# A change to a kernel

A Trainium2 kernel in raw Bass. Each change is traced through the code before it is run; then its result is given, and at the end why.

## The inputs

From the reference program:

~~~python
D_MODEL = 1024
BATCH = 1
SEQ = 1024
DEPTH = 1
DEC_BATCH = 8
DEC_SEQ = 4
PAST_LEN = 1024
PAGE_SIZE = 128
N_HEADS = 8
HEAD_DIM = 64
KV_HEADS = 4
ATT_WIDTH = N_HEADS * HEAD_DIM
IDX_HEADS = 8
IDX_DIM = 64
TOPK_MAX = 256
Q_BLOCK = 128
HG_HEADS = 4
HG_KDIM = 128
HG_VDIM = 128
HG_KWIDTH = HG_HEADS * HG_KDIM
HG_VWIDTH = HG_HEADS * HG_VDIM
HG_CHUNK = 64
D_FF = 2816
ROPE_THETA = 10000.0
NORM_EPS = 1e-6
_SEGMENTS = (ATT_WIDTH, KV_HEADS * HEAD_DIM, KV_HEADS * HEAD_DIM,
             IDX_HEADS * IDX_DIM, IDX_DIM, IDX_HEADS,
             HG_KWIDTH, HG_KWIDTH, HG_VWIDTH, HG_VWIDTH,
             D_MODEL, D_MODEL)
IN_COLS = sum(_SEGMENTS)
kernel_name = 'hybrid_dsa_hgrn2_macaron_step'
F32 = jnp.float32
~~~

The reference program's inputs, by name, type and shape:

~~~text
x_prompt: float32 [1, 1024, 1024]
x_sample: float32 [8, 4, 1024]
cache_k: float32 [1, 80, 128, 4, 64]
cache_v: float32 [1, 80, 128, 4, 64]
cache_idx_k: float32 [1, 80, 128, 64]
state_hgrn: float32 [1, 8, 4, 128, 128]
page_table: int32 [8, 8]
hg_lower_bound: float32 [2, 512]
ffn1_norm: float32 [1, 1024]
ffn1_w_gate: float32 [1, 1024, 2816]
ffn1_w_up: float32 [1, 1024, 2816]
ffn1_w_down: float32 [1, 2816, 1024]
mix_norm: float32 [1, 1024]
w_in: float32 [1, 1024, 5704]
q_norm: float32 [1, 64]
k_norm: float32 [1, 64]
hg_norm: float32 [1, 128]
w_branch_attn: float32 [1, 512, 1024]
w_branch_hgrn: float32 [1, 512, 1024]
w_out: float32 [1, 1024, 1024]
ffn2_norm: float32 [1, 1024]
ffn2_w_gate: float32 [1, 1024, 2816]
ffn2_w_up: float32 [1, 1024, 2816]
ffn2_w_down: float32 [1, 2816, 1024]
~~~

## The kernel

This version passes the check below. Parts that the changes do not touch are left out, as marked.

~~~python
import math
from contextlib import ExitStack
import numpy as np
import concourse.bass as bass
from concourse import mybir
from concourse.bass import DynSlice
F32 = mybir.dt.float32
F32R = mybir.dt.float32r
I32 = mybir.dt.int32
ACT = mybir.ActivationFunctionType
ALU = mybir.AluOpType
AX = mybir.AxisListType
P = 128
# ... lines 14 to 16 left out
TILES = SEQ // P
TT = TILES + 1
DB, DT = 8, 4
NS = DB * DT
T = SEQ + NS
# ... lines 22 to 31 left out
class Scope:
# ... lines 33 to 49 left out
    def ps(self, name, shape, dt=F32):
        return self.stack.enter_context(self.nc.psum_tensor(f"{self.tag}_{name}", shape, dt))
# ... lines 52 to 64 left out
def feed_forward(nc, tag, xT, hhi, hlo, gain, w_gate, w_up, w_down, ident, ones, x_in=None, gain_row=None, next_gain=None,
# ... lines 66 to 69 left out
    with Scope(nc, tag) as s:
# ... lines 71 to 129 left out
        def _(sp):
# ... lines 131 to 140 left out
            if x_in is not None:
# ... lines 142 to 148 left out
                sp.dma_start(ident[:, :], constants).then_inc(ident_in, 16)
# ... lines 150 to 205 left out
        def _(act):
# ... lines 207 to 218 left out
            def keep_x_low(n):
                act.wait_ge(x_turned, 2 * n + 1)
                nc.scalar.activation(xT[:, 0:HALF, tokens(n)], dn[:, 0, :].rearrange("p (a b) -> p a b", b=P)[:, :, 0:width(n)],
                                     ACT.Copy).then_inc(x_low_kept, 1)
            def keep_y_hi(n):
                for h in range(2):
                    act.wait_ge(y_turned, 2 * n + h + 1)
                    nc.scalar.activation(hhi[:, h * HALF:(h + 1) * HALF, tokens(n)], dn[:, 2 + h, :].rearrange(
                        "p (a b) -> p a b", b=P)[:, :, 0:width(n)], ACT.Copy).then_inc(y_hi_kept, 1)
# ... lines 228 to 243 left out
            def h_hi(e):
# ... lines 245 to 247 left out
                for h in range(2):
                    act.wait_ge(scaled, 2 * (e - E0) + h + 1)
                    k = slice(h * HALF, (h + 1) * HALF)
                    nc.scalar.activation(hhi[:, k, cols(c)], full[:, k, 0:size(c)], ACT.Copy).then_inc(h_hi_done, 1)
            def hi(i, u):
# ... lines 253 to 258 left out
                nc.scalar.activation(whi[:, u, :], raw[:, u % RAW, :], ACT.Copy).then_inc(w_hi_done, 1)
# ... lines 260 to 346 left out
        def _(dve):
# ... lines 348 to 437 left out
            def add_down(i, j):
# ... lines 439 to 441 left out
                nc.vector.scalar_tensor_tensor(x, dn[:, j % 4, 0:size(c)], 0.5, x, ALU.mult, ALU.add).then_inc(down_added, 1)
# ... lines 443 to 669 left out
def token_projections(nc, hhi, hlo, w_in, q_gain, k_gain, cos, sin, ident, qT_d, kT_d, qiT_d, kiT_d, wi_d, hv_d,
# ... lines 671 to 674 left out
    with Scope(nc, "tok") as s:
# ... lines 676 to 700 left out
        turn_done, kept_done = s.sem("turn_done"), s.sem("kept_done")
# ... lines 702 to 720 left out
        def _(sp):
# ... lines 722 to 736 left out
            for m in range(M):
# ... lines 738 to 764 left out
                if n == TT - 1 and turns(m):
                    sp.wait_ge(kept_done, count(turns, m + 1))
# ... lines 767 to 783 left out
        def _(pe):
            def turn(m):
# ... lines 786 to 788 left out
                if x >= 2:
                    pe.wait_ge(kept_done, x - 1)
# ... lines 791 to 794 left out
            for m in range(M):
# ... lines 796 to 802 left out
                for k in range(KD):
                    ps = proj[:, m % 4, 0:w]
# ... lines 805 to 812 left out
        def _(act):
            def hi(c):
# ... lines 815 to 818 left out
                nc.scalar.activation(whi[:, c % 2, :, 0:w], raw[:, c % 2, :, 0:w], ACT.Copy).then_inc(w_hi_done, 1)
            def keep(m):
# ... lines 821 to 833 left out
                nc.scalar.activation(dst, src, ACT.Copy).then_inc(kept_done, 1)
            hi(0)
            hi(1)
            for m in range(M):
# ... lines 838 to 842 left out
                nc.scalar.activation(taken[:, m % 4, 0:w], proj[:, m % 4, 0:w], ACT.Copy).then_inc(take_done, 1)
# ... lines 844 to 854 left out
        def _(dve):
# ... lines 856 to 871 left out
            for m in range(M):
# ... lines 873 to 908 left out
                else:
# ... lines 910 to 916 left out
                    nc.vector.tensor_tensor(o, a, b, ALU.add).then_inc(out_done, 1)
SLABS = TILES - 2 + 1
# ... lines 919 to 922 left out
SW = PAST + DT
# ... lines 924 to 932 left out
def index_scores(nc, scores, qiT_d, kiT_d, wi_d, pages, pages_in, same_token, new_floor, ident):
    with Scope(nc, "idx") as s:
# ... lines 935 to 1069 left out
        def split_hi(t):
# ... lines 1071 to 1073 left out
            nc.scalar.activation(q_both[:, t % 2, :, :], q_raw[:, :, :], ACT.Copy).then_inc(q_hi_done, 1)
        @block.scalar
        def _(act):
            act.wait_ge(kiT_in, 16)
            nc.scalar.activation(k_hi[:, :], k_raw, ACT.Copy).then_inc(k_hi_done, 1)
            act.wait_ge(spread_done, 1)
            nc.scalar.activation(wide_hi[:, :], wide, ACT.Copy).then_inc(wide_hi_done, 1)
            for b in range(DB):
                for x in range(2):
# ... lines 1083 to 1086 left out
                    nc.scalar.activation(past_hi[0:HD, b % 2, cols], turned[0:HD, x, :], ACT.Copy).then_inc(past_hi_done, 1)
# ... lines 1088 to 1153 left out
def select_keys_and_project(nc, scores, masks, hhi, hlo, w_in, feat_d, table, pages, pages_in, cache_k):
    with Scope(nc, "sel") as s:
# ... lines 1156 to 1173 left out
        proj_done, proj_read, kept_done = s.sem("proj_done"), s.sem("proj_read"), s.sem("kept_done")
# ... lines 1175 to 1181 left out
        def sections(engine, body, peel_last=False):
# ... lines 1183 to 1216 left out
        def _(pe):
            def body(n, i, pair, first):
                for u in range(2):
                    pe.wait_ge(w_lo_done, 2 * pair + u + 1)
                    for c in range(NCH):
# ... lines 1222 to 1224 left out
                        for k in range(KD):
                            w = slice(k * P, (k + 1) * P)
# ... lines 1227 to 1231 left out
        def _(act):
            def hi(u, pair):
                act.wait_ge(w_loaded[u], 16 * pair + 16)
                nc.scalar.activation(whi[:, u, :], raw[:, u, :], ACT.Copy).then_inc(w_hi_done, 1)
            def body(n, i, pair, first, last=False):
                kind, _, _, at = SECTIONS[n]
                for u in range(2):
# ... lines 1239 to 1241 left out
                    for c in range(NCH):
                        cols, w_c = slice(CHUNK[c][0], CHUNK[c][0] + CHUNK[c][1]), CHUNK[c][1]
                        act.wait_ge(proj_done, 6 * pair + 3 * u + c + 1)
                        if kind == "forget":
                            nc.scalar.activation(stage[:, u, 1, cols], proj[:, u, c, 0:w_c], ACT.Sigmoid, scale=-1.0
                                                 ).then_inc(kept_done, 1)
# ... lines 1248 to 1254 left out
                    if kind == "forget":
                        act.wait_ge(kept_done, 6 * i + 3 * u + 3)
# ... lines 1257 to 1264 left out
        def _(dve):
            steps = [0]
            def count_all(r):
                for x in range(SLABS):
# ... lines 1269 to 1272 left out
                    nc.vector.tensor_scalar(flags[:, 0:n], scores[:, x, 0:n], thr[:, x:x + 1].bitcast(F32), None,
                                            ALU.is_ge, ALU.add, accum_out=count[:, x:x + 1]).then_inc(passes, 1)
# ... lines 1275 to 1284 left out
            done(nc.vector.tensor_scalar(flip[:, :], count[:, :], TOPK - 0.5, -1.0, ALU.is_ge, ALU.add))
# ... lines 1286 to 1298 left out
            for x in range(SLABS):
                n = slab_width(x)
                sc, t = scores[:, x, 0:n], thr[:, x:x + 1].bitcast(F32)
                done(nc.vector.tensor_scalar(over[:, 0:n], sc, t, None, ALU.is_gt, ALU.add, accum_out=count[:, x:x + 1]))
                done(nc.vector.tensor_scalar(count[:, x:x + 1], count[:, x:x + 1], -1.0, float(TOPK), ALU.mult, ALU.add))
                done(nc.vector.tensor_scalar(equal[:, 0:n], sc, t, None, ALU.is_equal))
                done(nc.vector.tensor_tensor_scan(rank[:, 0:n], equal[:, 0:n], equal[:, 0:n], 0.0, ALU.add, ALU.max))
                done(nc.vector.scalar_tensor_tensor(equal[:, 0:n], rank[:, 0:n], count[:, x:x + 1], equal[:, 0:n],
                                                    ALU.is_le, ALU.mult))
                done(nc.vector.scalar_tensor_tensor(over[:, 0:n], equal[:, 0:n], -1.0, over[:, 0:n], ALU.add, ALU.add))
                done(nc.vector.tensor_scalar(masks[:, x, 0:n], over[:, 0:n], -MASKED, None, ALU.mult))
def attention(nc, mixed_d, masks, pages, first_pages_in, table, qT_d, kT_d, v_prompt, v_sample, cache_k, cache_v, causal, own,
              ident, values_in):
    SP_PAGES = 5
    FIRST = 3
    with Scope(nc, "att") as s:
# ... lines 1315 to 1342 left out
        big = s.ps("big", [P, 6 * 512])
        turned = s.ps("turned", [P, 2, 512])
# ... lines 1345 to 1446 left out
        def _(pe):
            def turn(b):
# ... lines 1449 to 1452 left out
                for f in range(4):
# ... lines 1454 to 1456 left out
                    for g in range(4):
                        last = nc.tensor.transpose(turned[:, x, g * PS:(g + 1) * PS],
                                                   pages[:, PAGES * (b % SLOTS) + 4 * x + g, f // 2 * P:(f // 2 + 1) * P], ident[:, :])
# ... lines 1460 to 1463 left out
            for b in range(DB):
# ... lines 1465 to 1468 left out
                for G in range(2):
                    for g in range(2):
                        r = slice(g * HD, (g + 1) * HD)
# ... lines 1472 to 1479 left out
            for f in range(4):
# ... lines 1481 to 1483 left out
                for g in range(4):
                    last = nc.tensor.transpose(turned[:, x, g * P:(g + 1) * P],
                                               probs[:, G, (4 * x + g) * PS:(4 * x + g + 1) * PS], ident[:, :])
# ... lines 1487 to 1489 left out
            for G in range(2):
                last = nc.tensor.transpose(big[0:NS, 512 + G * P:512 + (G + 1) * P],
                                           new_probs[:, G, :, :].rearrange("p b j -> p (b j)"), ident[:, :])
# ... lines 1493 to 1495 left out
            for G in range(2):
                for g in range(2):
                    r = slice(g * HD, (g + 1) * HD)
# ... lines 1499 to 1503 left out
            def mix_pages(b):
                pe.wait_ge(pages_in[b % SLOTS], 16 * (PAGES * (DB // SLOTS - 1) + SP_PAGES * (b // SLOTS + 1)))
                pe.wait_ge(values_in[b % SLOTS], 16 * (PAGES - SP_PAGES) * (b // SLOTS + 1))
                for G in range(2):
                    for g in range(2):
                        r = slice(g * HD, (g + 1) * HD)
# ... lines 1510 to 1532 left out
            def turn_probs(a):
                t, h = steps[a]
                pe.wait_ge(exp_done, a + 1)
                for x in range(1 if t < 4 else 2):
# ... lines 1537 to 1540 left out
                    for j in range(4 * x, min(4 * x + 4, t + 1)):
                        last = nc.tensor.transpose(turned[:, x, (j - 4 * x) * P:(j - 4 * x + 1) * P],
                                                   probs[:, a % 3, j * P:(j + 1) * P], ident[:, :])
# ... lines 1544 to 1555 left out
            def turn_out(t):
# ... lines 1557 to 1561 left out
                for n in range(4):
                    last = nc.tensor.transpose(back_ps[:, n * P:(n + 1) * P], heads[:, n * P:(n + 1) * P], ident[:, :])
# ... lines 1564 to 1577 left out
        def _(act):
            act.wait_ge(spread_done, 1)
            for b in range(DB):
                for G in range(2):
# ... lines 1582 to 1584 left out
                    nc.scalar.activation(past[:, b % 2, G, 512:1024], turned[:, 1, :], ACT.Copy).then_inc(high_kept, 1)
# ... lines 1586 to 1590 left out
            for G in range(2):
                act.wait_ge(page_turned, 4 * DB + 2 * G + 2)
                nc.scalar.activation(s_probsT[:, G, 4:8, :].rearrange("p a b -> p (a b)"), turned[:, 1, :], ACT.Copy
                                     ).then_inc(high_kept, 1)
            act.wait_ge(s_new, 2)
            for a in range(len(steps) + 5):
# ... lines 1597 to 1608 left out
                if 2 <= a <= len(steps) + 1 and steps[a - 2][0] >= 4:
# ... lines 1610 to 1612 left out
                    nc.scalar.activation(probsT[:, a % 2, 4:t + 1, :],
                                         turned[:, 1, 0:(t - 3) * P].rearrange("p (a b) -> p a b", b=P), ACT.Copy
                                         ).then_inc(high_ready, 1)
                if a == FIRST + DB:
                    act.wait_ge(s_out, DB)
                    for G in range(2):
                        nc.scalar.activation(new_out[:, 2 * G:2 * G + 2, :],
                                             s_out_ps[:, G, :].rearrange("p (r t) -> p r t", t=NS), ACT.Copy
                                             ).then_inc(s_kept, 1)
                if a >= 12 and (a - 4) % HEADS == 0:
# ... lines 1623 to 1626 left out
                    nc.scalar.activation(tile_out[:, t % 2, :, :], back_ps.rearrange("p (a b) -> p a b", b=P), ACT.Copy
                                         ).then_inc(out_kept, 1)
        @block.vector
        def _(dve):
# ... lines 1631 to 1642 left out
            for G in range(2):
                nc.vector.tensor_tensor_reduce(logits[:, G, :], masks[:, SLABS - 1, :], big[:, 1536 * G:1536 * G + SW], 1.0,
                                               FLOOR, ALU.add, ALU.max, top[:, G:G + 1]).then_inc(s_logits, 1)
# ... lines 1646 to 1665 left out
            for a in range(len(steps) + 5):
# ... lines 1667 to 1681 left out
                if a < len(steps):
# ... lines 1683 to 1689 left out
                    m = masks[:, t - 2, 0:n] if t >= 2 else causal_sb[:, (1 - t) * P:2 * P]
                    nc.vector.tensor_tensor_reduce(logits[:, a % 2, 0:n], m, big[:, a % 2 * 1024:a % 2 * 1024 + n], 1.0,
                                                   FLOOR, ALU.add, ALU.max, top[:, a % 2:a % 2 + 1]).then_inc(masked, 1)
# ... lines 1693 to 1704 left out
LEVELS = [64, 32, 16, 8, 4, 2, 1]
NL = len(LEVELS) + 1
UW = SEQ // 2 + NS
def recurrence(nc, mixed_d, feat_d, hv_d, state_in, state_prompt, state_sample, bound, hg_gain, resets, level_masks, owner,
               ident, ones, xT, x_d, x_in, w_raw, load_first):
    with Scope(nc, "hg") as s:
# ... lines 1711 to 1714 left out
        kd = s.sb("kd", [P, T])
        kk = s.sb("kk", [P, T])
        tiny = s.sb("tiny", [P, 1])
        decay = s.sb("decay", [P, NL, UW])
        qL = s.sb("qL", [P, NL, T])
        kL = s.sb("kL", [P, NL, T])
        hv = s.sb("hv", [P, TT, P])
        st = s.sb("st", [P, DB, P])
        gate = s.sb("gate", [P, T])
        kept = s.sb("kept", [P, NL, P])
        attn = s.sb("attn", [P, 2, P])
        kdT = s.sb("kdT", [P, 2, P])
        S = s.sb("S", [P, 2, P])
        own_v = s.sb("own_v", [NS, DB, P])
        new_st = s.sb("new_st", [P, DB, P])
        oT = s.sb("oT", [P, T])
# ... lines 1731 to 1736 left out
        masks = s.sb("masks", [P, NL, P])
        own = s.sb("own", [NS, DB])
        lb_in = s.sb("lb_in", [P, 2, HG])
        lb = s.sb("lb", [P, HG])
        omlb = s.sb("omlb", [P, HG])
        lmax = s.sb("lmax", [P, HG])
# ... lines 1743 to 1753 stand in the diff
        f_loaded, k_loaded, q_loaded, hv_loaded, gate_loaded = (two("f_loaded"), two("k_loaded"), two("q_loaded"),
                                                                two("hv_loaded"), two("gate_loaded"))
        st_loaded, bound_in, reset_in, masks_in, gain_in, own_in = (s.sem("st_loaded"), s.sem("bound_in"), s.sem("reset_in"),
                                                                     s.sem("masks_in"), s.sem("gain_in"), s.sem("own_in"))
# ... lines 1758 to 1762 left out
        pairs_done, kept_done, attn_done = s.sem("pairs_done"), s.sem("kept_done"), s.sem("attn_done")
        folded, zeroed = s.sem("folded"), s.sem("zeroed")
        kd_turned, kdT_ready, o_done, o_kept = s.sem("kd_turned"), s.sem("kdT_ready"), s.sem("o_done"), s.sem("o_kept")
        st_done, S_ready = s.sem("st_done"), s.sem("S_ready")
        own_ready, new_done, new_scaled, new_ready, new_stored = (s.sem("own_ready"), s.sem("new_done"), s.sem("new_scaled"),
                                                                  s.sem("new_ready"), s.sem("new_stored"))
# ... lines 1769 to 1773 left out
        UNITS = 2 * HG
        CHUNKS_OF = (range(0, TILES // 2), range(TILES // 2, TT))
        COLS = (slice(0, SEQ // 2), slice(SEQ // 2, T))
        WIDTH = (SEQ // 2, T - SEQ // 2)
        def wait(engine, sem, value):
            if not isinstance(value, int) or value > 0:
                engine.wait_ge(sem, value)
        def chunks_through(h, u):
            return TT * h + CHUNKS_OF[u][-1] + 1
        def heads(engine, unit):
            def both(h, first=False, last=False):
                unit(h, 0, (h, 1), None if first else (h - 1, 1))
                unit(h, 1, None if last else (h + 1, 0), (h, 0))
            both(0, first=True)
# ... lines 1788 to 1790 left out
        def tile(n):
            return slice(n * P, (n + 1) * P) if n < TILES else slice(SEQ, T)
# ... lines 1793 to 1795 left out
        def span(n, u):
            lo = COLS[u].start
            return slice(lo, COLS[u].stop if LEVELS[n - 1] <= 2 else lo + SEQ // 2)
        def within(n, u):
            return slice(0, span(n, u).stop - span(n, u).start)
        @block.sync
        def _(sp):
            sp.dma_start(lb_in[:, :, :], bound).then_inc(bound_in, 16)
            def feat(b, h, u, dst, sem):
                sp.dma_start(dst[:, COLS[u]], feat_d[DynSlice(b + h, 1)][:, :, COLS[u]].rearrange("a p t -> (a p) t")
                             ).then_inc(sem[u], 16)
            def load_f(h, u):
                wait(sp, G_ready, 2 * h + u - 1)
                feat(8, h, u, f, f_loaded)
            def load(h, u):
                wait(sp, pairs_done, chunks_through(h - 1, u))
                feat(12, h, u, kL[:, NL - 1, :], k_loaded)
                feat(0, h, u, qL[:, NL - 1, :], q_loaded)
                wait(sp, o_done, chunks_through(h - 1, u))
                lo = u * TILES // 2
                sp.dma_start(hv[:, lo:lo + TILES // 2, :],
                             hv_d[lo * P:lo * P + SEQ // 2, DynSlice(P * h, P)].rearrange("(n p) v -> p n v", p=P)
                             ).then_inc(hv_loaded[u], 16)
                if u == 1:
                    sp.dma_start(hv[0:NS, TILES, :], hv_d[SEQ:T, DynSlice(P * h, P)]).then_inc(hv_loaded[u], 16)
# ... lines 1821 to 1835 left out
            sp.dma_start(masks[:, :, :], level_masks).then_inc(masks_in, 16)
# ... lines 1837 to 1841 left out
            def unit(h, u, after, before):
# ... lines 1843 to 1850 left out
                if u == 1:
                    sp.wait_ge(S_ready, TILES * h + TILES)
                    sp.dma_start(state_prompt[DynSlice(h, 1)].rearrange("a k v -> (a k) v"), S[:, 1, :]
                                 ).then_inc(S_stored, 16)
                    sp.wait_ge(new_ready, h + 1)
                    sp.dma_start(state_sample[DynSlice(h, 1)].rearrange("a k b v -> (a k) b v"), new_st[:, :, :]
# ... lines 1857 to 1866 left out
        def _(pool):
# ... lines 1868 to 1887 left out
            for n in range(1, NL):
                for u in range(2):
                    zero = nc.gpsimd.memset(half(kL[:, n - 1, span(n, u)], n, 1), 0.0)
# ... lines 1891 to 1897 left out
        def _(act):
# ... lines 1899 to 1902 left out
            def logs(h, u):
                U = 2 * h + u
                act.wait_ge(k_loaded[u], 16 * h + 16)
                nc.scalar.activation(kL[:, NL - 1, COLS[u]], kL[:, NL - 1, COLS[u]], ACT.Copy,
                                     scale=omlb[:, DynSlice(h, 1)]).then_inc(k_ready, 1)
                act.wait_ge(k_ready, U + 1)
                nc.scalar.activation(kk[:, COLS[u]], kL[:, NL - 1, COLS[u]], ACT.Ln, bias=tiny[:, 0:1]).then_inc(kk_logged, 1)
                act.wait_ge(f_ready, U + 1)
                nc.scalar.activation(f[:, COLS[u]], f[:, COLS[u]], ACT.Ln).then_inc(log_ready, 1)
            def total_decay(h, u):
                U = 2 * h + u
                act.wait_ge(G_ready, U + 1)
                wait(act, S_ready, TILES * (h - 1) + TILES // 2 * (u + 1))
# ... lines 1916 to 1919 left out
            def decays(h, u, passes):
                U = 2 * h + u
                lo = COLS[u].start
                for n in passes:
                    act.wait_ge(dist_ready, (NL - 1) * U + max(n, 1))
                    if n == 0:
                        wait(act, kd_turned, chunks_through(h - 1, u))
                        if u == 1:
                            e = kd[:, SEQ:T]
                            nc.scalar.activation(e, e, ACT.Exp)
                        for c in range(TILES // 2):
                            end = lo + (c + 1) * P
                            e = nc.scalar.activation(kd[:, end - P:end], kk[:, end - P:end], ACT.Exp, bias=G[:, end - 1:end])
                    elif n == 1:
                        wait(act, pairs_done, chunks_through(h - 1, u))
                        wait(act, qL_ready, (NL - 1) * (U - 1) + 1)
                        for c in range(TILES // 2):
                            at, x = c * P, lo + c * P
                            nc.scalar.activation(kL[:, 0, x:x + HD], kk[:, x:x + HD], ACT.Exp, bias=G[:, x + HD - 1:x + HD])
                            e = nc.scalar.activation(decay[:, 1, at + HD:at + P], G[:, x + HD:x + P], ACT.Exp,
                                                     bias=middle[:, u, c:c + 1])
                    else:
                        k = half(kL[:, n - 1, span(n, u)], n, 0)
# ... lines 1943 to 1946 left out
            def square(h, u):
                V, w = 2 * h + u, WIDTH[u]
                act.wait_ge(o_kept, chunks_through(h, u))
                wait(act, root_ready, V)
                nc.scalar.activation(sq[:, 0:w], oT[:, COLS[u]], ACT.Square).then_inc(squared, 1)
# ... lines 1952 to 1958 left out
            def keep_kd(h, n):
                w = P if n < TILES else NS
                act.wait_ge(kd_turned, TT * h + n + 1)
                if n >= 2:
                    act.wait_ge(st_done, TILES * h + n - 1)
# ... lines 1964 to 1970 stand in the diff
                nc.scalar.activation(oT[:, tile(n)], o_ps[:, n % 2, 0:w], ACT.Copy).then_inc(o_kept, 1)
            def unit(h, u, after, before):
                if before:
                    square(*before)
                keep_kd(h, CHUNKS_OF[u][0])
                for j, n in enumerate(CHUNKS_OF[u]):
                    if n != CHUNKS_OF[u][-1]:
                        keep_kd(h, n + 1)
# ... lines 1979 to 1995 left out
            decays(0, 0, range(1, NL))
# ... lines 1997 to 2000 left out
        def _(dve):
            nc.vector.memset(tiny[:, :], 1.0e-37).then_inc(tiny_set, 1)
            for n in range(1, NL):
                for u in range(2):
                    zero = nc.vector.memset(half(qL[:, n - 1, span(n, u)], n, 0), 0.0)
# ... lines 2006 to 2012 left out
            nc.vector.tensor_tensor(lsum[:, :], lexp[:, 0, :], lexp[:, 1, :], ALU.add).then_inc(bound_step, 1)
# ... lines 2014 to 2018 left out
            nc.vector.tensor_scalar(omlb[:, :], lb[:, :], -1.0, 1.0, ALU.mult, ALU.add).then_inc(bound_ready, 1)
            dve.wait_ge(bound_ready, 2)
            def forget(h, u):
                dve.wait_ge(f_loaded[u], 16 * h + 16)
                nc.vector.tensor_scalar(f[:, COLS[u]], f[:, COLS[u]], omlb[:, DynSlice(h, 1)], lb[:, DynSlice(h, 1)],
                                        ALU.mult, ALU.add).then_inc(f_ready, 1)
            def scan(h, u):
# ... lines 2026 to 2028 left out
                wait(dve, decay_ready, NL * (U - 1))
                dve.wait_ge(reset_in, 16)
                nc.vector.tensor_tensor_scan(G[:, COLS[u]], reset[:, COLS[u]], f[:, COLS[u]], 0.0, ALU.mult, ALU.add
                                             ).then_inc(G_ready, 1)
                dve.wait_ge(q_loaded[u], 16 * h + 16)
                q = qL[:, NL - 1, COLS[u]]
                nc.vector.tensor_scalar(q, q, float(P) ** -0.5, None, ALU.mult).then_inc(q_ready, 1)
                dve.wait_ge(G_ready, U + 1)
            def distances(h, u, passes):
                U = 2 * h + u
                lo = COLS[u].start
                for n in passes:
                    if n == 0:
# ... lines 2042 to 2045 left out
                        if u:
                            wait(dve, kd_turned, chunks_through(h - 1, u))
                            ends = G[:, SEQ:T].rearrange("p (n b) -> p n b", b=DT)[:, :, DT - 1:DT]
                            nc.vector.tensor_tensor(kd[:, SEQ:T].rearrange("p (n b) -> p n b", b=DT),
                                                    kk[:, SEQ:T].rearrange("p (n b) -> p n b", b=DT),
                                                    ends.broadcast_to([P, DB, DT]), ALU.add)
                        starts = G[:, lo:lo + SEQ // 2].rearrange("p (c t) -> p c t", t=P)[:, :, HD - 1]
                        last = nc.vector.tensor_scalar(middle[:, u, :], starts, -1.0, None, ALU.mult)
                    else:
# ... lines 2055 to 2058 left out
                        wait(dve, qL_ready, (NL - 1) * (U - 1) + n)
                        nc.vector.tensor_tensor(half(decay[:, n, within(n, u)], n, 1), half(G[:, x], n, 1), at, ALU.subtract)
                        last = nc.vector.tensor_tensor(half(kL[:, n - 1, x], n, 0), half(kk[:, x], n, 0), at, ALU.add)
                    last.then_inc(dist_ready, 1)
            def carried_queries(h, u):
# ... lines 2064 to 2066 left out
                wait(dve, o_done, chunks_through(h - 1, u))
                nc.vector.tensor_tensor(q_in[:, COLS[u]], qL[:, NL - 1, COLS[u]], eG[:, COLS[u]], ALU.mult
                                        ).then_inc(q_in_ready, 1)
            def queries(h, u, passes):
                U = 2 * h + u
                for n in passes:
                    dve.wait_ge(decay_ready, NL * U + n + 1)
                    nc.vector.tensor_tensor(half(qL[:, n - 1, span(n, u)], n, 1), half(qL[:, NL - 1, span(n, u)], n, 1),
                                            half(decay[:, n, within(n, u)], n, 1), ALU.mult
                                            ).then_inc(qL_ready, 1)
            def chunk(h, n):
                w = P if n < TILES else NS
                lv = 0 if n < TILES else NL - 3
# ... lines 2080 to 2086 stand in the diff
                if n < TILES:
                    nc.vector.tensor_tensor(kept[:, 0:4, :], kept[:, 0:4, :], kept[:, 4:8, :], ALU.add).then_inc(folded, 1)
                    dve.wait_ge(folded, F + 1)
                    nc.vector.tensor_tensor(kept[:, 0:2, :], kept[:, 0:2, :], kept[:, 2:4, :], ALU.add).then_inc(folded, 1)
                    dve.wait_ge(folded, F + 2)
                    wait(dve, o_done, TT * h + max(n - 1, 0))
                    nc.vector.tensor_tensor(attn[:, n % 2, :], kept[:, 0, :], kept[:, 1, :], ALU.add).then_inc(attn_done, 1)
                else:
                    wait(dve, o_done, TT * h + max(n - 1, 0))
                    nc.vector.tensor_reduce(attn[0:w, n % 2, 0:w], kept[0:w, lv:NL, 0:w].rearrange("p l t -> p t l"), AX.X,
                                            ALU.add).then_inc(attn_done, 1)
                if n < TILES:
                    dve.wait_ge(st_done, TILES * h + n + 1)
                    wait(dve, S_ready, TILES * h + n)
                    wait(dve, o_done, TT * h + n)
                    if n == 1:
# ... lines 2103 to 2111 stand in the diff
                wait(dve, new_done, h)
                nc.vector.tensor_tensor(own_v[:, :, :], hv[0:NS, TILES:TT, :].broadcast_to([NS, DB, P]),
                                        own[:, :].unsqueeze(2).broadcast_to([NS, DB, P]), ALU.mult).then_inc(own_ready, 1)
                dve.wait_ge(st_loaded, 16 * h + 16)
                wait(dve, new_stored, 16 * h)
                wait(dve, new_ready, h)
                ends = eG[:, SEQ:T].rearrange("p (b j) -> p b j", j=DT)[:, :, DT - 1:DT]
                nc.vector.tensor_tensor(new_st[:, :, :], st[:, :, :], ends.broadcast_to([P, DB, P]), ALU.mult
                                        ).then_inc(new_scaled, 1)
# ... lines 2121 to 2127 stand in the diff
                wait(dve, multiplied, 2 * V)
                if u == 0:
                    v, total = var[:, 0:w], sum_ps[:, 0, 0:w]
                else:
                    v, total = var[:, 0:w].rearrange("p (c t) -> p c t", c=2), sum_ps[:, :, 0:w // 2]
                nc.vector.tensor_scalar(v, total, 1.0 / P, EPS, ALU.mult, ALU.add).then_inc(var_ready, 1)
            def factor(h, u):
                V, w = 2 * h + u, WIDTH[u]
                dve.wait_ge(multiplied, 2 * V + 2)
                nc.vector.tensor_scalar(tmp[:, 0:w], tmp[:, 0:w], -0.5, 1.5, ALU.mult, ALU.add).then_inc(factor_ready, 1)
            def norm(h, u):
# ... lines 2139 to 2142 left out
                nc.vector.scalar_tensor_tensor(rec[:, COLS[u]], oT[:, COLS[u]], gain[:, 0:1], root[:, 0:w], ALU.mult,
                                               ALU.mult).then_inc(normed, 1)
            def unit(h, u, after, before):
                for j, n in enumerate(CHUNKS_OF[u]):
# ... lines 2147 to 2160 left out
                    if after and j == 3:
                        distances(*after, (6, 7))
                        queries(*after, range(3, NL))
# ... lines 2164 to 2171 left out
            distances(0, 0, (0, *range(2, NL)))
            carried_queries(0, 0)
            queries(0, 0, range(1, NL))
            heads(dve, unit)
            variance(HG - 1, 1)
            factor(HG - 1, 1)
            norm(HG - 1, 1)
        @block.tensor
        def _(pe):
# ... lines 2181 to 2208 stand in the diff
                    last.then_inc(new_done, 1)
            def outputs(h, n):
                w = P if n < TILES else NS
                pe.wait_ge(attn_done, TT * h + n + 1)
                wait(pe, o_kept, TT * h + max(n - 1, 0))
                o = o_ps[:, n % 2, :]
                last = nc.tensor.matmul(o[:, 0:w], hv[0:w, n, :], attn[0:w, n % 2, 0:w], start=True, stop=(n == 0))
                if 0 < n < TILES:
                    pe.wait_ge(S_ready, TILES * h + n)
                    last = nc.tensor.matmul(o[:, 0:w], S[:, (n + 1) % 2, :], q_in[:, tile(n)], start=False, stop=True)
                if n == TILES:
                    pe.wait_ge(st_loaded, 16 * h + 16)
                    for b in range(DB):
# ... lines 2222 to 2232 left out
            def unit(h, u, after, before):
                U = 2 * h + u
                pe.wait_ge(zeroed, 2)
                pe.wait_ge(qL_ready, (NL - 1) * (U + 1))
                pe.wait_ge(decay_ready, NL * (U + 1))
                pe.wait_ge(q_in_ready, U + 1)
                pe.wait_ge(hv_loaded[u], 16 * (u + 1) * (h + 1))
                first, end = CHUNKS_OF[u][0], CHUNKS_OF[u][-1]
# ... lines 2241 to 2243 left out
                for n in CHUNKS_OF[u]:
# ... lines 2245 to 2263 left out
def merge(nc, xT, x_in, mixed_d, feat_d, w_attn, w_hgrn, w_out, raw, w_loaded):
    RING = 3
    with Scope(nc, "merge") as s:
# ... lines 2267 to 2274 left out
        both = s.sb("both", [P, 2, CH])
        ps = s.ps("ps", [P, 2, 2, 512])
        out_ps = s.ps("out_ps", [P, 4, 512])
# ... lines 2278 to 2290 left out
        def pairs(engine, body):
# ... lines 2292 to 2325 left out
        def _(pool):
# ... lines 2327 to 2336 left out
            pairs(pool, body)
        @block.scalar
        def _(act):
            def hi(u):
                nc.scalar.activation(whi[:, u, :], raw[:, u, :], ACT.Copy).then_inc(w_hi_done, 1)
            for n, (c, j) in enumerate(parts):
                act.wait_ge(branch_in[n % RING], 16 * (n // RING) + 16)
                nc.scalar.activation(part_of(bhi, c, j), branch[:, n % RING, :, :], ACT.Copy).then_inc(b_hi_done, 1)
# ... lines 2345 to 2362 left out
        def _(dve):
# ... lines 2364 to 2366 left out
            def gate(i, u, c, first):
# ... lines 2368 to 2371 left out
                for m in range(2):
                    g = gates[:, y % 2, m, :]
                    nc.vector.tensor_tensor(g, g, ps[:, y % 2, m, 0:CH], ALU.mult).then_inc(mult_done, 1)
                dve.wait_ge(mult_done, 2 * e + 2)
                nc.vector.tensor_tensor(both[:, y % 2, :], gates[:, y % 2, 0, :], gates[:, y % 2, 1, :], ALU.add
# ... lines 2377 to 2383 left out
            def add(i, u, c):
# ... lines 2385 to 2387 left out
                nc.vector.tensor_tensor(x, x, out_ps[:, y % 3, 0:CH], ALU.add).then_inc(out_added, 1)
# ... lines 2389 to 2414 left out
            with dve.Fori(0, 3) as i:
                for u in range(2):
                    for c in range(NCH):
                        add(i, u, c)
                    lo(u, i + 5)
            for u in range(2):
                for c in range(NCH):
                    add(3, u, c)
        @block.tensor
        def _(pe):
            def body(kind, i, pair, first):
                for u in range(2):
                    pe.wait_ge(w_lo_done, 2 * pair + u + 1)
                    for c in range(NCH):
                        y = 3 * u + c
                        cols = slice(c * CH, (c + 1) * CH)
                        if kind == 0:
                            if not (first and y < 2):
                                pe.wait_ge(gated, 12 * i + 2 * y - 2)
                            for m in range(2):
                                for k in range(4):
                                    if first and u == 0 and k % 2 == 0:
                                        pe.wait_ge(b_lo_done, 4 * c + 2 * m + k // 2 + 1)
                                    w = slice((4 * m + k) * P, (4 * m + k + 1) * P)
                                    last = split_product(nc, ps[:, y % 2, m, 0:CH], whi[:, u, w], wlo[:, u, w],
                                                         bhi[:, 4 * m + k, cols], blo[:, 4 * m + k, cols], k == 0, k == 3)
                            last.then_inc(ps_done, 1)
                        else:
# ... lines 2443 to 2446 left out
                            for k in range(KD):
                                w = slice(k * P, (k + 1) * P)
# ... lines 2449 to 2460 left out
def build(nc, a, o):
    scratch = {name: nc.dram_tensor(f"scratch_{name}", shape, F32).ap()
               for name, shape in (("qT", (4, P, T)), ("kT", (2, P, T)), ("qiT", (4, P, T)), ("kiT", (1, P, T)),
                                   ("wi", (T, HEADS)), ("hv", (T, HG * P)), ("feat", (FEATS, P, T)), ("mixed", (8, P, T)),
# ... lines 2465 to 2468 left out
    with Scope(nc, "core") as s:
        ident = s.sb("ident", [P, P])
# ... lines 2471 to 2475 left out
        with Scope(nc, "front") as front:
            hhi = front.sb("hhi", [P, KD, TP], F32R, side="right", align=512)
            hlo = front.sb("hlo", [P, KD, TP], F32R, side="right", align=512)
            with Scope(nc, "x1") as x1:
                xT = x1.sb("xT", [P, KD, T], align=512)
                feed_forward(nc, "ff1", xT, hhi, hlo, None, a["ffn1_w_gate"], a["ffn1_w_up"], a["ffn1_w_down"], ident, ones,
                             x_in=(a["x_prompt"], a["x_sample"]), gain_row=a["ffn1_norm"][0], next_gain=a["mix_norm"],
                             constants=a["t_ident"], x_out=scratch["x"])
            with Scope(nc, "proj") as proj:
                with Scope(nc, "fetch") as fetch:
                    idx_pages = fetch.sb("idx_pages", [P, DB * PAGES, HD])
                    token_projections(nc, hhi, hlo, a["w_in"], a["q_norm"], a["k_norm"], a["t_cos"], a["t_sin"], ident,
                                      scratch["qT"], scratch["kT"], scratch["qiT"], scratch["kiT"], scratch["wi"],
                                      scratch["hv"], rows["k_prompt"], rows["k_sample"], rows["v_prompt"], rows["v_sample"],
# ... lines 2490 to 2492 left out
                    index_scores(nc, scores, scratch["qiT"], scratch["kiT"], scratch["wi"], idx_pages, idx_pages_in,
                                 a["t_same_token"], a["t_new_floor"], ident)
                mix = Scope(nc, "mix").__enter__()
                masks = mix.sb("masks", [P, SLABS, SW], mybir.dt.bfloat16)
                pages = mix.sb("pages", [P, SLOTS * PAGES, KV * HD])
                select_keys_and_project(nc, scores, masks, hhi, hlo, a["w_in"], scratch["feat"], table, pages, first_pages_in,
                                        cache_k)
        attention(nc, scratch["mixed"], masks, pages, first_pages_in, table, scratch["qT"], scratch["kT"], rows["v_prompt"],
                  rows["v_sample"], cache_k, cache_v, a["t_causal"], a["t_own"], ident, values_in)
        mix.__exit__(None, None, None)
        with Scope(nc, "rear") as rear:
            xT = rear.sb("xT", [P, KD, T], align=512)
            with Scope(nc, "join") as join:
# ... lines 2506 to 2511 left out
                recurrence(nc, scratch["mixed"], scratch["feat"], scratch["hv"],
# ... lines 2513 to 2515 left out
                           a["t_resets"], a["t_levels"], a["t_owner"], ident, ones, xT, scratch["x"], x_in, w_raw, load_first)
# ... lines 2517 to 2519 left out
            feed_forward(nc, "ff2", xT, hhi, hlo, a["ffn2_norm"], a["ffn2_w_gate"], a["ffn2_w_up"], a["ffn2_w_down"], ident,
# ... lines 2521 to 2544 left out
def kernel(**inputs):
# ... lines 2546 to 2549 left out
    for name, v in inputs.items():
# ... lines 2551 to 2553 left out
        elif name == 'hg_lower_bound':
            v = v.reshape(2, HG, P).transpose(2, 0, 1)
        elif name == 'hg_norm':
# ... lines 2557 to 2569 left out
~~~

## The check

Each version is built for the chip and then run in the instruction-level simulator with its race detector on. The run must end, and the outputs must be finite and agree with the reference within bounds. A version can fail by a data race, a semaphore race, a deadlock, NaN or inf, wrong values, a read of memory that it has not written, or a refusal by the build. The simulator fills memory that was never written with NaN and refuses most reads of bytes that still belong to an earlier tile.

## Change 1, to the kernel above

~~~diff
--- before.py
+++ after.py
@@ -1743,11 +1743,11 @@
         lexp = s.sb("lexp", [P, 2, HG])
         lsum = s.sb("lsum", [P, HG])
         gain = s.sb("gain", [P, 1])
-        pairs = s.ps("pairs", [P, NL, P])
-        o_ps = s.ps("o_ps", [P, 2, 512])
-        kd_ps = s.ps("kd_ps", [P, 512])
-        st_ps = s.ps("st_ps", [P, 512])
+        pairs = s.ps("pairs", [P, 2, NL, P])
+        o_ps = s.ps("o_ps", [P, 4, P])
+        kd_st = s.ps("kd_st", [P, 4, P])
         sum_ps = s.ps("sum_ps", [P, 2, 512])
+        kd_ps, st_ps = kd_st[:, 0, :], kd_st[:, 1, :]
         tmp = sq
         def two(name):
             return [s.sem(f"{name}{u}") for u in range(2)]
@@ -1964,7 +1964,7 @@
                 else:
                     wait(act, st_done, TILES * h)
                     wait(act, new_done, h)
-                nc.scalar.activation(kdT[0:w, n % 2, :], kd_ps[0:w, 0:P], ACT.Copy).then_inc(kdT_ready, 1)
+                nc.scalar.activation(kdT[0:w, n % 2, :], kd_ps[0:w, :], ACT.Copy).then_inc(kdT_ready, 1)
             def keep_o(h, n):
                 w = P if n < TILES else NS
                 act.wait_ge(o_done, TT * h + n + 1)
@@ -2080,7 +2080,7 @@
                 dve.wait_ge(pairs_done, TT * h + n + 1)
                 wait(dve, attn_done, TT * h + n)
                 dve.wait_ge(masks_in, 16)
-                nc.vector.tensor_tensor(kept[0:w, lv:NL, 0:w], pairs[0:w, lv:NL, 0:w], masks[0:w, lv:NL, 0:w], ALU.mult
+                nc.vector.tensor_tensor(kept[0:w, lv:NL, 0:w], pairs[0:w, n % 2, lv:NL, 0:w], masks[0:w, lv:NL, 0:w], ALU.mult
                                         ).then_inc(kept_done, 1)
                 dve.wait_ge(kept_done, TT * h + n + 1)
                 F = 2 * TILES * h + 2 * n
@@ -2103,9 +2103,9 @@
                         wait(dve, S_stored, 16 * h)
                     if n:
                         nc.vector.scalar_tensor_tensor(S[:, n % 2, :], S[:, (n + 1) % 2, :], eG[:, n * P + P - 1:n * P + P],
-                                                       st_ps[:, 0:P], ALU.mult, ALU.add).then_inc(S_ready, 1)
+                                                       st_ps, ALU.mult, ALU.add).then_inc(S_ready, 1)
                     else:
-                        nc.vector.tensor_copy(S[:, 0, :], st_ps[:, 0:P]).then_inc(S_ready, 1)
+                        nc.vector.tensor_copy(S[:, 0, :], st_ps).then_inc(S_ready, 1)
             def own_values(h):
                 dve.wait_ge(hv_loaded[1], 32 * h + 32)
                 dve.wait_ge(own_in, 16)
@@ -2121,7 +2121,7 @@
             def new_states(h):
                 dve.wait_ge(new_scaled, h + 1)
                 dve.wait_ge(new_done, h + 1)
-                nc.vector.tensor_tensor(new_st[:, :, :], new_st[:, :, :], pairs[:, :, :], ALU.add).then_inc(new_ready, 1)
+                nc.vector.tensor_tensor(new_st[:, :, :], new_st[:, :, :], pairs[:, 1, :, :], ALU.add).then_inc(new_ready, 1)
             def variance(h, u):
                 V, w = 2 * h + u, WIDTH[u]
                 dve.wait_ge(summed, V + 1)
@@ -2181,28 +2181,29 @@
             def pair_products(h, n):
                 w = P if n < TILES else NS
                 lv = 0 if n < TILES else NL - 3
-                wait(pe, kept_done, TT * h + n)
-                if n == 0:
+                if n == 1:
                     wait(pe, new_ready, h)
+                else:
+                    wait(pe, kept_done, TT * h + max(n - 1, 0))
                 for x in range(lv, NL):
-                    last = nc.tensor.matmul(pairs[0:w, x, 0:w], kL[:, x, tile(n)], qL[:, x, tile(n)], start=True,
+                    last = nc.tensor.matmul(pairs[0:w, n % 2, x, 0:w], kL[:, x, tile(n)], qL[:, x, tile(n)], start=True,
                                             stop=True)
                 last.then_inc(pairs_done, 1)
             def turn(h, n):
                 w = P if n < TILES else NS
                 wait(pe, kdT_ready, TT * h + n)
-                nc.tensor.transpose(kd_ps[0:w, 0:P], kd[:, tile(n)], ident[:, :]).then_inc(kd_turned, 1)
+                nc.tensor.transpose(kd_ps[0:w, :], kd[:, tile(n)], ident[:, :]).then_inc(kd_turned, 1)
             def states(h, n):
                 pe.wait_ge(kdT_ready, TT * h + n + 1)
                 if n < TILES:
                     wait(pe, S_ready, TILES * h + n)
-                    nc.tensor.matmul(st_ps[:, 0:P], kdT[:, n % 2, :], hv[:, n, :], start=True, stop=True
+                    nc.tensor.matmul(st_ps, kdT[:, n % 2, :], hv[:, n, :], start=True, stop=True
                                      ).then_inc(st_done, 1)
                 else:
-                    pe.wait_ge(kept_done, TT * h + TT)
+                    pe.wait_ge(kept_done, TT * h + TILES)
                     pe.wait_ge(own_ready, h + 1)
                     for x in range(2):
-                        last = nc.tensor.matmul(pairs[:, 4 * x:4 * x + 4, :].rearrange("p a b -> p (a b)"),
+                        last = nc.tensor.matmul(pairs[:, 1, 4 * x:4 * x + 4, :].rearrange("p a b -> p (a b)"),
                                                 kdT[0:NS, n % 2, :],
                                                 own_v[:, 4 * x:4 * x + 4, :].rearrange("p a b -> p (a b)"),
                                                 start=True, stop=True)
~~~

### Trace

**1. Hunks, in order.**
- Allocation: `pairs` becomes [P,2,NL,P]. `o_ps` shrinks from [P,2,512] to [P,4,P]. `kd_ps` and `st_ps` become slices 0 and 1 of one tensor `kd_st` [P,4,P]. `sum_ps` is unchanged.
- `keep_kd`: the source is `kd_ps[0:w, :]`.
- `chunk`: reads `pairs[0:w, n % 2, ...]`, and the S update reads `st_ps` directly.
- `new_states`: reads `pairs[:, 1, :, :]`.
- `pair_products`: writes slot n % 2. The wait is `new_ready` at n == 1, otherwise `kept_done`, one chunk looser for n >= 2 and unchanged at n == 0.
- `turn`, `states`: new slices. The sample states go to `pairs[:, 1, ...]` after `kept_done` TT*h+TILES.

**2. PSUM space.** NL is 8, so one `pairs` slot is 8 × 128 × 4 = 4096 B, two banks, and both slots take four. `o_ps` is 4 × 128 × 4 = 2048 B, one bank. `kd_st` is one bank and `sum_ps` two. The total is 4+1+1+2 = 8 banks, exactly the 16 KiB. The old layout was 2+2+1+1+2 = 8 as well. It fits.

**3. Shapes.** `kd_st[:, 0, :]` is [P,128]. `kd_ps[0:w, :]` takes 128 columns, as the transpose of `kd[:, tile(n)]` does (P columns out, w partitions). The product `pairs[0:w, n % 2, lv:NL, 0:w]` matches `kept` and `masks`. Each half `pairs[:, 1, 4x:4x+4, :]` is 512 fp32, one whole bank (bank 2 or 3 of the tensor), so one matmul stays inside a bank. `o_ps[:, n % 2, :]` is now 128 wide and `o[:, 0:w]` uses at most 128. The operands are legal.

**4. Is slot 0 of `pairs` safe to overwrite?** For h = 0: n = 0 waits for nothing on a fresh slot. n = 2 waits `kept_done` >= 1, chunk 0 read. n = 8 waits >= 7, chunk 6 read. For h = 1, n = 0 waits >= 9, which includes chunk 8 of head 0, the last user of slot 0. This closes on `wait(pe, kept_done, TT * h + max(n - 1, 0))`.

**5. Is slot 1 safe?** n = 3 waits >= 2, chunk 1 read. n = 7 waits >= 6, chunk 5 read. `states(h, 8)` waits TT*h+8, chunk 7 read, before it writes slot 1. Chunk 8 may still be under read in slot 0, levels 5 to 7, bank 1; the states write banks 2 and 3, so no bank is shared. Next head, n = 1 waits `new_ready` h, which fires after `new_states` has read slot 1. Slot 1 closes too.

**6. Can the moved waits deadlock?** `new_ready` h is now needed at n = 1 instead of n = 0, and the `kept_done` thresholds fell. Each wait is at or later than its old place, with no larger value. Nothing new can block. DVE alone increments `kept_done` and `new_ready`, so their counts stay monotone. `kL` and `qL` rewriting is still held by `pairs_done`, which the matmuls still increment in order.

**7. Accumulation flags in the shared banks.** A matmul with `start=True` clears written bits across its bank. In `kd_st` each state product is one start-and-stop matmul, and a transpose accumulates nothing. In `o_ps`, group n+1 starts after group n's last matmul, since TensorE runs matmuls in program order and `outputs` finishes one chunk's group before the next. No open group is cleared, and data bytes stay. Values are unharmed.

**8. Does one bank for both `o_ps` buffers leave PE and ACT in it at once?** Formerly slot 0 and slot 1 were 2048 B apart, in separate banks. Now they are 512 B apart in one. `outputs(h, n)` waits `wait(pe, o_kept, TT * h + max(n - 1, 0))`. For h = 0, n = 3 that is `o_kept` >= 2, so outputs 0 and 1 are copied, while ACT may be in `activation(oT[...], o_ps[:, 0, 0:w])` for chunk 2. PE meanwhile writes `o_ps[:, 1, ...]` in the same bank and the same quadrants. The other waits are `attn_done` 4, whose producer waits `o_done` >= 2, and `S_ready` 3, whose update for chunk 2 waits `o_done` >= 2. None names the ACT copy of chunk 2. One indirect order remains conceivable, through a later `kdT_ready`, if the unit on PE put `states(n+1)` before `outputs(n)`; that ordering is in left-out lines.

**9. `kd_st`: PE transpose against the DVE read of `st_ps`.** The read for chunk n waits `st_done` n+1 and ends at `S_ready` n+1. `turn` waits only `kdT_ready`, that is, ACT has emptied the kd columns. `states(n+1)` waits `S_ready` n+1, but `turn` has no such wait. Since `keep_kd(n)` needs `st_done` of n-1 chunks, turns can lead only a little, so in steady state some turn falls between `states(n)` and `states(n+1)`. Example: after `states(h, 2)`, a turn of chunk 3 or 4 needs `kdT_ready` 3 or 4, and DVE may still be reading `st_ps` for S(2). The transpose writes bytes 0 to 511 of the bank while DVE reads 512 to 1023. The old tensors, each [P,512], put those in different banks.

**10. `kd_st`: ACT against the others.** `keep_kd(n+1)` reads `kd_ps` after `kd_turned`; its only state wait for n+1 >= 2 is `st_done` n, so PE may be writing `st_ps` in `states(n)` at that time if the turn was issued ahead. DVE reading `st_ps` for chunk n can also overlap ACT's `keep_kd(n+1)`. The Trainium skill's PSUM page says that any two engines among TensorE, ScalarE and VectorE in one bank and quadrant at once collide, disjoint columns and read-read pairs included, and that guards must go by bank.

**11. Can left-out lines close all of these?** The order within PE's unit is left out. An order closing step 8 by putting `states(n+1)` ahead still leaves the `kd_st` pairs of steps 9 and 10, for which the printed waits carry only byte-level dependencies. `sum_ps` keeps its two banks and is untouched.

**12. Weighing.** The double-buffered `pairs` is sound in count and slot, and no wrong value, hang or refusal is expected. The packing of `o_ps` and of `kd_st` removed bank separation while the waits stayed as they were for separate banks. The `kd_st` transpose against the S update is met first, from the early chunks of head 0, with the `o_ps` pair close behind. The forecast is a PSUM bank conflict reported as a data race. The residual doubt is whether unseen ordering on PE serialises the pairs, or whether the detector compares bytes only.

Verdict before the run: it fails with a data race (chance of passing: 23 in 100).

### Result

The version failed with a data race.

~~~text
PsumBankConflict: PSUM bank conflict (core 0): DVE READ(hg_kd_st) and the earlier PE WRITE(hg_kd_st) both use PSUM bank 5, partitions 0-31, and nothing orders them: the earlier instruction is PE instruction #10671 and engine DVE is only synchronized with PE instructions through #10662.
Prior Instruction I-16967 :  PE Matmult wait:S[hg_kdT_ready]>=1 out=[dt.float32@hg_kd_st_set:[[512, 128], [1, 128]]] in=[dt.float32@core_ident_set:[[128, 128], [1, 128]], dt.float32@hg_kd_set+128:[[1056, 128], [1, 128]]] start_tensor_calc=True stop_tensor_calc=True is_transpose=True tile_size=(128, 128) tile_position=(0, 0)  update:S[hg_kd_turned]++1
Current Instruction I-16039 : DVE TensorCopy wait:S[hg_st_done]>=1 out=[dt.float32@hg_S_set:[[256, 128], [1, 128]]] in=[dt.float32@hg_kd_st_set+128:[[512, 128], [1, 128]]]  update:S[hg_S_ready]++1
~~~

## Trying a fix

Step 9 found it: PE #10671 is turn(0, 1), waiting only `kdT_ready` 1, while DVE copies S(0) from `hg_kd_st`, bank 5, synchronized with PE through #10662. `turn` needs S(n - 1) finished. Step 8's `o_ps` slip needs the previous ACT copy awaited too.

~~~diff
--- before.py
+++ after.py
@@ -2193,4 +2193,5 @@
                 w = P if n < TILES else NS
                 wait(pe, kdT_ready, TT * h + n)
+                wait(pe, S_ready, TILES * h + n)
                 nc.tensor.transpose(kd_ps[0:w, :], kd[:, tile(n)], ident[:, :]).then_inc(kd_turned, 1)
             def states(h, n):
@@ -2212,5 +2213,5 @@
                 w = P if n < TILES else NS
                 pe.wait_ge(attn_done, TT * h + n + 1)
-                wait(pe, o_kept, TT * h + max(n - 1, 0))
+                wait(pe, o_kept, TT * h + n)
                 o = o_ps[:, n % 2, :]
                 last = nc.tensor.matmul(o[:, 0:w], hv[0:w, n, :], attn[0:w, n % 2, 0:w], start=True, stop=(n == 0))
~~~

Turn n now follows S(n - 1), and ACT's read of the turned tile follows through `kd_turned`; `states` already waits `kdT_ready`. Outputs n follows copy n - 1. No space changes. The risk is deadlock: S(n - 1) must need nothing PE issues after turn n. The message places states(0, 0) before turn(0, 1), and S(n - 1) needs only outputs through n - 2, likely earlier. The left-out unit order is the remaining doubt. Chance of passing: 77 in 100.

The patched version passed the check.

The run confirms that the added waits bring in no deadlock and that no bank conflict is left to report; no chip ran the patched version. The patch cures the fault. The `o_kept` hunk was not tested alone, and no message named `o_ps`; whether `o_ps` needed it rests on the left-out PE order. Given up: the transpose's overlap with the S update, and outputs overlapping the previous copy. Separate banks for `kd_ps` and `st_ps` would also remove the reported pair, if one were freed.

## Why change 1 failed

The rule is the Trainium skill's, on its PSUM page: guard PSUM by bank and quadrant, not by bytes. That page measured TensorE writes against VectorE reads at disjoint columns raising the error, with colliding reads mostly wrong, so a chip would be harmed when the two overlap. Before the change `kd_ps` and `st_ps` were each [P, 512], a bank apiece, so no order between them was needed.

The trace in hindsight. The forecast was right, and step 9 decided it. Its example set S(2) against a turn of chunk 3 or 4; the message shows the same kind of pair already with S(0) and turn(0, 1).

Steps 8 and 11 left the PE order in the unit open, since it stands in left-out lines. The result shows that those lines put no order between the DVE read for S(0) and turn(0, 1). It also settles the doubt in step 12 whether the detector compares bytes only: it does not.

The ACT pairs of step 10 and the `o_ps` pair of step 8 never came to a report. The patched version orders them as well: ACT's read of a turned tile follows `wait(pe, S_ready, TILES * h + n)` through `kd_turned`, and `outputs` waits `wait(pe, o_kept, TT * h + n)`.

To carry over. When a change packs PSUM tensors that had their own banks into one bank, check every pair of engines that touches any slice for an order by bank and quadrant, since waits that were enough for separate banks protect only their own bytes.
